# A change to a kernel

A Trainium2 kernel in Tile. Each change is traced through the code before it is run; then its result is given, and at the end why.

## The inputs

From the reference program:

~~~python
D_MODEL = 1024
BATCH = 1
SEQ = 1024
DEPTH = 1
CHUNK = 64
D_MIX = D_MODEL
POOL_W = D_MIX // 2
POOL_WINDOWS = (2, 4, 8, 16)
N_POOL = len(POOL_WINDOWS)
POOL_GROUP = POOL_W // N_POOL
ATT_W = D_MIX - POOL_W
N_HEADS = 8
HEAD_DIM = ATT_W // N_HEADS
LEFT_CHUNKS = 8
BAND = (LEFT_CHUNKS + 1) * CHUNK
MAX_REL = 128
N_REL = 2 * MAX_REL + 1
D_FF = 2816
CONV_K = 3
PLE_DIM = 256
IN_COLS = POOL_W + 3 * ATT_W
EPS = 1e-6
kernel_name = "hybrid_pool_chunkattn_convffn_ple"
_drawn_inputs = setup_inputs
def setup_inputs(seed: int = 0) -> dict:
    key = jax.random.key(seed)
    ks = jax.random.split(key, 20)
    f32 = jnp.float32
    nrm = lambda k, shape, s: (jax.random.normal(k, shape, f32) * s).astype(f32)
    return {
        "x": nrm(ks[0], (BATCH, SEQ, D_MODEL), 1.0),
        "p": nrm(ks[1], (DEPTH, BATCH, SEQ, PLE_DIM), 1.0),
        "norm_mix_g": 1.0 + nrm(ks[2], (DEPTH, D_MODEL), 0.02),
        "w_in": nrm(ks[3], (DEPTH, D_MODEL, IN_COLS), D_MODEL ** -0.5),
        "pool_w": nrm(ks[4], (DEPTH, N_POOL, POOL_GROUP, POOL_GROUP), POOL_GROUP ** -0.5),
        "pool_b": nrm(ks[5], (DEPTH, POOL_W), 0.01),
        "pool_scale": 1.0 + nrm(ks[6], (DEPTH, POOL_W), 0.1),
        "rel_bias": nrm(ks[7], (DEPTH, N_HEADS, N_REL), 0.5),
        "w_out": nrm(ks[8], (DEPTH, D_MIX, D_MODEL), 0.5 * D_MIX ** -0.5),
        "norm_ffn_g": 1.0 + nrm(ks[9], (DEPTH, D_MODEL), 0.02),
        "w_up": nrm(ks[10], (DEPTH, D_MODEL, 2 * D_FF), D_MODEL ** -0.5),
        "conv_w": nrm(ks[11], (DEPTH, CONV_K, D_FF), CONV_K ** -0.5),
        "conv_b": nrm(ks[12], (DEPTH, D_FF), 0.01),
        "w_down": nrm(ks[13], (DEPTH, D_FF, D_MODEL), 0.5 * D_FF ** -0.5),
        "norm_ple_g": 1.0 + nrm(ks[14], (DEPTH, D_MODEL), 0.02),
        "w_ple_gate": nrm(ks[15], (DEPTH, D_MODEL, D_MODEL), D_MODEL ** -0.5),
        "b_ple_gate": nrm(ks[16], (DEPTH, D_MODEL), 0.01),
        "w_ple": nrm(ks[17], (DEPTH, PLE_DIM, D_MODEL), 0.5 * PLE_DIM ** -0.5),
        "final_g": 1.0 + nrm(ks[18], (D_MODEL,), 0.02),
    }
def setup_inputs(seed=0):
    import zlib
    import numpy as np
    out = dict(_drawn_inputs(seed))
    spreads = {}
    factors = {'norm_mix_g': 8.0,
     'pool_b': 42.288,
     'rel_bias': 3.711,
     'norm_ffn_g': 6.795,
     'conv_b': 39.396,
     'norm_ple_g': 64.0,
     'b_ple_gate': 64.0,
     'final_g': 8.423,
     'p': 2.801,
     'w_ple_gate': 4.211,
     'w_ple': 2.81}
    for name, (base, spread) in spreads.items():
        noise = np.random.default_rng([zlib.crc32(name.encode()), seed]).standard_normal(out[name].shape)
        drawn = base * np.exp(spread * noise) if base else spread * noise
        out[name] = __import__('jax').numpy.asarray(drawn.astype(out[name].dtype))
    for name, factor in factors.items():
        out[name] = (out[name] * factor).astype(out[name].dtype)
    return out
~~~

## The kernel

This version passes the check below. Parts that the changes do not touch are left out, as marked.

~~~python
import numpy as np
import concourse.bass as bass
import concourse.tile as tile
from concourse import mybir
F32 = mybir.dt.float32
F32R = mybir.dt.float32r
AF = mybir.ActivationFunctionType
ALU = mybir.AluOpType
P = 128
SEQ = 1024
D = 1024
KT = D // P
NTOK = SEQ // P
N_HEADS = 8
HD = 64
BANDT = 5
# ... lines 17 to 23 left out
BIG = 3.0e38
# ... lines 25 to 28 left out
C_PS = C_PB + 4
C_GF = C_PS + 4
C_GP = C_GF + KT
# ... lines 32 to 34 left out
FORMS = {
    1: ((0, 0),),
    2: ((0, 1),),
    3: ((0, 1), (0, 0), (1, 0), (1, 1)),
    4: ((1, 1),),
    5: ((1, 1), (1, 0)),
    6: ((1, 1), (1, 0), (0, 0)),
    7: ((1, 0), (0, 0)),
}
DOWN_W = {1: ((0, 0),), 2: ((0, 1),), 5: ((1, 0), (1, 1)), 4: ((1, 1),), 6: ((0, 0),), 7: ((1, 0), (0, 0)), 3: ((0, 1),)}
DOWN_A = {1: ((0, 0),), 2: ((1, 0),), 5: ((0, 0), (0, 1)), 4: ((1, 0), (0, 0), (0, 1), (1, 1)), 6: ((1, 1),),
          7: ((0, 1), (1, 1)), 3: ((1, 1),)}
# ... lines 47 to 70 stand in the diff
          w_gate, w_ple, out):
    nc = tc.nc
    act, dve, pe, pool, sp = nc.scalar, nc.vector, nc.tensor, nc.gpsimd, nc.sync
    with tc.tile_pool(name="sb", bufs=1) as sb, \
            tc.tile_pool(name="ps", bufs=1, space=bass.MemoryType.PSUM) as pp, \
            tc.manual_schedule(engines={mybir.EngineType.PE}):
        vec = sb.tile([P, NVEC], F32, name="vec")
        small = sb.tile([P, 88], F32, name="small")
        R = sb.tile([P, 32768], F32R, name="R")
        F = sb.tile([P, 15488], F32, name="F")
        ident = sb.tile([P, P], F32, name="ident")
        PS = pp.tile([P, 8, 512], F32, name="PS")
# ... lines 83 to 85 left out
        def r(kb, n):
            if kb >= 128:
                return B[:, int((kb - 128) * KW):int((kb - 128) * KW) + n]
            return R[:, int(kb * KW):int(kb * KW) + n]
        def f(kb, n):
            return F[:, int(kb * KW):int(kb * KW) + n]
        def rv(ap):
            return ap.bitcast(F32)
        def mm3(ps, ahi, alo, bhi, blo, first, last, more=False):
            pe.matmul(ps, ahi, bhi, start=first, stop=False, skip_group_check=more)
            pe.matmul(ps, ahi, blo, start=False, stop=False, skip_group_check=more)
            pe.matmul(ps, alo, bhi, start=False, stop=last, skip_group_check=more)
        def split(src, hi, lo, pinned=False):
            both = (act.activation(hi, src, AF.Copy),
                    dve.tensor_tensor(lo, src, rv(hi), ALU.subtract))
            if pinned:
                for i in both:
                    tc.keep_in_program_order(i)
        mhalf = small[:, 0:1]
        pool.memset(mhalf, -0.5)
        pool.memset(ident, 0.0)
        pool.affine_select(out=ident, in_=ident, compare_op=ALU.not_equal, fill=1.0, base=0,
# ... lines 108 to 131 stand in the diff
        T1 = f(54.25, 272)
        T2 = f(55.3125, 272)
        otmp = f(56.375, 256)
        xraw = [f(22 + 4 * k, 1024) for k in range(KT)]
        wvraw = [f(12 + 2 * s, 512) for s in range(4)]
        ones = small[:, 76:77]
        dve.memset(ones, 1.0)
        rawo = [f(2 * s, 512) for s in range(4)]
        rawn = [0, 0]
        def load(src, n=1024):
            t = raw[rawn[0] % 2][:, 0:n]
            rawn[0] += 1
            sp.dma_start(t, src)
            return t
# ... lines 146 to 148 left out
        wv2 = [r(b, 2048).rearrange("p (k c) -> p k c", k=KT) for b in (120, 128)]
        VT0 = 3
        def v_mm(t, k, ps, wv):
            ts_ = slice((t % 4) * P, (t % 4 + 1) * P)
            mm3(ps, XTH[t // 4][:, k, ts_], XTL[t // 4][:, k, ts_], wv[0][:, k], wv[1][:, k],
# ... lines 154 to 166 left out
        dve.memset(rv(warm), 0.0)
        for _ in range(WARM):
            pe.matmul(PS[:, 7], warm[:, 0:P], warm, start=True, stop=True)
        blocks = {(0, 0): (0, 1), (0, 1): (1, 2), (1, 1): (2, 4), (3, 1): (4, 8)}
        def squared(k):
            act.activation(xraw[k], xraw[k], AF.Square)
            if k:
                dve.tensor_tensor(xraw[0], xraw[0], xraw[k], ALU.add)
        for k in range(KT):
            xs = xraw[k]
            for h in range(2):
# ... lines 178 to 180 left out
                if k % 2 and h:
                    sp.dma_start(wvraw[k // 2], w_v[0, :, (k - 1) * 256:(k + 1) * 256])
# ... lines 183 to 186 left out
            for h in range(2):
                xk = xs[:, h * 512:(h + 1) * 512]
                act.activation(XTH[h][:, k], xk, AF.Copy, scale=g)
                dve.scalar_tensor_tensor(XTL[h][:, k], xk, g, rv(XTH[h][:, k]), ALU.mult, ALU.subtract)
                if h == 0:
                    split(wq[:, k], w0h[:, k], w0l[:, k])
            if k % 2:
                wv = wvraw[k // 2].rearrange("p (k c) -> p k c", k=2)
                split(wv, wv1[0][:, k - 1:k + 1], wv1[1][:, k - 1:k + 1])
# ... lines 196 to 203 left out
        for t in range(NTOK):
            pe.matmul(PS[:, 7, t:t + 1], xraw[0][:, t * P:(t + 1) * P], ones, start=True, stop=True)
        dve.tensor_scalar(rstd_tok, PS[:, 7, 0:NTOK], 1.0 / D, EPS, ALU.mult, ALU.add)
        pool.tensor_tensor(rstd_tok, rstd_tok, mhalf.to_broadcast([P, NTOK]), ALU.pow)
        start_mm(KT - 1)
        start_v(KT - 1)
        def v_out(t, half, ps):
            s = rstd_tok[:, t:t + 1]
            pv = ps.rearrange("p (h c) -> p h c", h=4)
            hs = slice(4 * half, 4 * half + 4)
            hi, lo = V[:, t, hs, 0:HD], V[:, t, hs, HD:2 * HD]
            act.activation(hi, pv, AF.Copy, scale=s)
            dve.scalar_tensor_tensor(lo, pv, s, rv(hi), ALU.mult, ALU.subtract)
# ... lines 217 to 240 stand in the diff
                fn()
            del later[:n]
        def rstd_rows(h):
            for t in range(4):
                pe.transpose(PS[:, 7, t * P:(t + 1) * P], rstd_tok[:, 4 * h + t:4 * h + t + 1].to_broadcast([P, P]),
                             ident)
            act.activation(rstd_bc[:, h * 512:(h + 1) * 512], PS[:, 7], AF.Copy)
            for c in range(2):
                qk_out(c, h, PS[:, 2 * c + h])
        def v_tile(t):
            for k in range(KT):
                v_mm(t, k, v_ps(t), wv1)
        for t in range(VT0):
            v_out(t, 0, v_ps(t))
        for t in range(VT0, NTOK):
            if t < VT0 + 2:
# ... lines 257 to 341 stand in the diff
            for ks in (slice(0, 4), slice(4, 8)):
                act.activation(hi[:, ks], t[:, ks], AF.Copy)
                eng.tensor_tensor(lo[:, ks], t[:, ks], rv(hi[:, ks]), ALU.subtract)
            for h in range(2):
                bankn[0] += 1
                bank = bankn[0] % 2
# ... lines 348 to 367 stand in the diff
                    v_mm(t, k, PS[:, bank, 0:256], wv2)
                    if k % 2:
                        yield True
                with tc.high_priority(AHEAD):
# ... lines 372 to 386 stand in the diff
                n = HIST + 256
                u = U[:, g, q * 256:q * 256 + n]
                src, dst, m, lo_ = u, T1, 1, 0
                while m < win:
                    lo_ += m
                    later.append(lambda d=dst[:, lo_:n], x=src[:, lo_:n], y=src[:, lo_ - m:n - m]:
                                 eng.tensor_tensor(d, x, y, ALU.add))
                    src, dst = dst, (T2 if dst is T1 else T1)
                    m *= 2
                later.append(lambda q=q, u=u, src=src: pool_out(g, q, u, src, eng))
        def pool_out(g, q, u, src, eng):
            win, n, f0 = WINDOWS[g], HIST + 256, HIST
            if q == 0:
                f0 = HIST + win
                eng.tensor_tensor(src[:, HIST:f0], src[:, HIST:f0], cnt[:, 0:win], ALU.mult)
                eng.tensor_tensor(u[:, HIST:f0], src[:, HIST:f0], u[:, HIST:f0], ALU.subtract)
            if g >= 2:
                eng.tensor_tensor(src[:, f0:n], src[:, f0:n], cnt[:, win - 1:win].to_broadcast([P, n - f0]), ALU.mult)
                eng.tensor_tensor(u[:, f0:n], src[:, f0:n], u[:, f0:n], ALU.subtract)
            else:
                eng.scalar_tensor_tensor(u[:, f0:n], src[:, f0:n], 1.0 / win, u[:, f0:n], ALU.mult, ALU.subtract)
        def mix(g):
            if g == 2:
                t = load(pool_w, 512)
                split(t, pwh, pwl)
            yh, yl = ya[g % 2]
            a32 = a32s[g % 2]
            split(U[:, g, HIST:], yh, yl)
            for h in range(2):
                hs = slice(h * 512, (h + 1) * 512)
                ps = PS[:, 6 + h]
                gs = slice(g * P, (g + 1) * P)
                mm3(ps, pwh[:, gs], pwl[:, gs], yh[:, hs], yl[:, hs], True, True)
                act.activation(a32[:, hs], ps, AF.Identity, bias=pbs[:, g:g + 1],
                               scale=vec[:, C_PS + g:C_PS + g + 1])
                split(a32[:, hs], catp[h][:, g, 0], catp[h][:, g, 1])
        def out_weights(n, cs):
            for c in cs:
# ... lines 425 to 427 left out
                split(t.rearrange("p (d m) -> p d m", d=4), wo[n][:, :, c, 0], wo[n][:, :, c, 1])
        def out_mm(d, h, bank, cs, first, last):
            for i, c in enumerate(cs):
                cat = cato[h] if c >= 4 else catp[h]
                w_ = wo[d // 4][:, d % 4, c]
                mm3(PS[:, bank], w_[:, 0], w_[:, 1], cat[:, c % 4, 0], cat[:, c % 4, 1],
                    first and i == 0, last and i == len(cs) - 1)
        catp = [r(16 * h, 4096).rearrange("p (c x t) -> p c x t", c=4, x=2) for h in range(2)]
        cato = [r(64 + 16 * h, 4096).rearrange("p (c x t) -> p c x t", c=4, x=2) for h in range(2)]
        ya = [(r(144 + 8 * s, 1024), r(148 + 8 * s, 1024)) for s in range(2)]
        pwh, pwl = r(128, 512), r(130, 512)
        a32s = [f(8, 1024), f(12, 1024)]
        pbs = small[:, 72:76]
        dve.tensor_tensor(pbs, vec[:, C_PB:C_PB + 4], vec[:, C_PS:C_PS + 4], ALU.mult)
# ... lines 442 to 500 stand in the diff
            for c in range(4):
                with tc.high_priority(AHEAD):
                    split(o32[:, c, hs], cato[h][:, c, 0], cato[h][:, c, 1])
        HS = [slice(0, 512), slice(512, 1024)]
        H = [f(8 + 4 * d, 1024) for d in range(KT)]
        tmp = [f(b, 512) for b in (48, 52.25, 50, 54.25)]
        Gb = f(48, 2 + SEQ)
        Yb = f(52.25, 1024)
        stat = [small[:, b:b + 4] for b in (24, 28, 32, 36, 56, 60)]
        nst = [0]
        class Norm:
            def __init__(self, ts, acc, sq, ssq_bank, out_bank, whole=True):
                self.whole = whole
                self.ts, self.acc, self.sq, self.n = ts, acc, sq, 0
                self.nt = (ts.stop - ts.start) // P
# ... lines 516 to 520 left out
            def add(self, d, eng=dve):
                src = H[d][:, self.ts]
                self.q = self.sq[self.n % len(self.sq)]
                if self.n == 0:
                    act.activation(self.acc, src, AF.Square)
                else:
                    act.activation(self.q, src, AF.Square)
                    if self.n < KT - 1 or self.whole:
                        eng.tensor_tensor(self.acc, self.acc, self.q, ALU.add)
                self.n += 1
            def sums(self):
                for t in range(self.nt):
                    ts_ = slice(t * P, (t + 1) * P)
# ... lines 534 to 536 left out
                dve.tensor_scalar(self.s, self.ssq, 1.0 / D, EPS, ALU.mult, ALU.add)
                pool.tensor_tensor(self.s, self.s, mhalf.to_broadcast([P, self.nt]), ALU.pow)
            def rows(self, dst=None):
                for t in range(self.nt):
                    pe.transpose(self.out[:, t * P:(t + 1) * P], self.s[:, t:t + 1].to_broadcast([P, P]), ident)
                if dst is not None:
                    act.activation(dst, self.out, AF.Copy)
# ... lines 544 to 548 left out
        for z, d in enumerate(first_d):
# ... lines 550 to 556 left out
        tc.keep_in_program_order(act.activation(small[:, 2:3], mhalf, AF.Gelu))
        norm_a = Norm(HS[0], tmp[0], tmp[2:3], 6, 6)
        norm_b = Norm(HS[1], tmp[1], tmp[3:4], 6, 6, False)
        for z, d in enumerate(first_d):
            out_mm(d, 0, first_b[z], pooled, False, True)
            dve.tensor_tensor(H[d][:, HS[0]], H[d][:, HS[0]], PS[:, first_b[z]], ALU.add)
            norm_a.add(d)
        b_pool.__exit__(None, None, None)
        v_pool = tc.tile_pool(name="v", bufs=1)
        V = v_pool.__enter__().tile([P, SEQ], F32, name="V")
        t_pool = tc.tile_pool(name="b2", bufs=1)
        TB = t_pool.__enter__().tile([P, 7168], F32, name="TB")
        hn = [[V[:, n * 512:(n + 1) * 512] if n < 2 else TB[:, (n - 2) * 512:(n - 1) * 512]
# ... lines 570 to 573 left out
        def put(n, j, src):
            split(src, *forms[n][j])
# ... lines 576 to 585 left out
        for i, (fi, n) in enumerate(order):
# ... lines 587 to 594 left out
        def fetch(upto):
            while fetched[0] < len(loads) and loads[fetched[0]][0] < upto and not used[fetched[0] % len(rawu)]:
                _, owner, (v, z) = loads[fetched[0]]
# ... lines 598 to 603 left out
        def summed(to, a, b, op=ALU.add):
            return dve.tensor_tensor(rawu[to], rawu[a], rawu[b], op)
        def prepare(upto):
            while prepared[0] < min(upto, len(order)):
# ... lines 608 to 614 left out
                else:
# ... lines 616 to 624 left out
                    elif n == 7:
                        if fi > 1:
                            summed(a11, a21, a12)
                        summed(a21, a21, a22, ALU.subtract)
# ... lines 629 to 631 left out
                with tc.high_priority(AHEAD):
                    split(rawu[t].rearrange("p (k c) -> p k c", k=4), w_[:, 0], w_[:, 1])
                for q in done_with:
                    used[q] = False
        def product(bank, first):
# ... lines 637 to 640 left out
            for k in range(4):
                mm3(PS[:, bank], w_[:, 0, k], w_[:, 1, k], *form[k], first and k == 0, k == 3, not first)
            done[0] += 1
            prepare(i + 4)
        def weighted(h, d):
            act.activation(hn[h][d], H[d][:, HS[h]], AF.Copy, scale=vec[:, C_GF + d:C_GF + d + 1])
# ... lines 647 to 652 left out
        for z, d in enumerate((0, 4, 1, 5, 2, 6, 3, 7)):
            k = z // 2
            out_mm(d, 1, z % 6, range(8), True, True)
            dve.tensor_tensor(H[d][:, HS[1]], H[d][:, HS[1]], PS[:, z % 6], ALU.add)
            norm_b.add(d)
            weighted(1, d)
            if z == 0:
                norm_a.sums()
            if z == 1:
                norm_a.rows(rst[:, HS[0]])
            if d < 4:
                pool.tensor_tensor(part[k % 2], b11[k], b12[k], ALU.subtract)
                put(5, k, part[k % 2])
            else:
                dve.tensor_tensor(b12[k], b12[k], b22[k], ALU.subtract)
                dve.tensor_tensor(b11[k], b11[k], b12[k], ALU.subtract)
# ... lines 669 to 672 left out
            for j in {2: (0,), 4: (1,), 5: (2,), 7: (3,)}.get(z, ()):
                pool.tensor_tensor(b21[j], b21[j], b11[j], ALU.subtract)
# ... lines 675 to 680 left out
        def keep(dst, bank, scale=1.0):
            with tc.high_priority(AHEAD):
                act.activation(dst, PS[:, bank], AF.Copy, scale=scale)
        def seed(to, bank, scale=1.0):
            with tc.high_priority(AHEAD):
                act.activation(PS[:, to], PS[:, bank], AF.Copy, scale=scale)
        def step(fi, n):
# ... lines 688 to 699 left out
            elif n == 3:
                if fi == 0:
                    norm_b.rows(rst[:, HS[1]])
                dve.tensor_tensor(G2, PS[:, z], u2, ALU.subtract)
                dve.tensor_tensor(G2, G2, rst[:, HS[1]], ALU.mult)
                gate(fi, HS[1] if fi in halved else slice(0, SEQ))
            elif n == 7:
                if fi > 1:
                    seed(w, y)
                else:
                    keep(V[:, HS[0]], y)
                dve.tensor_tensor(V[:, HS[1]], PS[:, y], p5, ALU.subtract)
            elif n == 4:
                if fi > 1:
                    dve.tensor_tensor(V[:, HS[0]], PS[:, w], rst[:, HS[0]], ALU.mult)
                else:
                    dve.tensor_tensor(V[:, HS[0]], PS[:, w], V[:, HS[0]], ALU.add)
                    dve.tensor_tensor(V[:, HS[0]], V[:, HS[0]], rst[:, HS[0]], ALU.mult)
        def gate0(bank):
            dve.tensor_tensor(Gb[:, 2:2 + 512], PS[:, bank], rst[:, HS[0]], ALU.mult)
        def gate(fi, ts):
            a, b = ts.start, ts.stop
            y = Yb[:, ts]
            def cw(j):
                return vec[:, C_CW + j * NF + fi:C_CW + j * NF + fi + 1]
            act.activation(y, Gb[:, 2 + a:2 + b], AF.Identity, bias=vec[:, C_CB + fi:C_CB + fi + 1], scale=cw(2))
            dve.scalar_tensor_tensor(y, Gb[:, 1 + a:1 + b], cw(1), y, ALU.mult, ALU.add)
            dve.scalar_tensor_tensor(y, Gb[:, a:b], cw(0), y, ALU.mult, ALU.add)
            act.activation(y, y, AF.Gelu)
        def values_in(ts, negative=None):
            b = max(ts.start, 512)
            if ts.stop > b:
                dve.tensor_tensor(V[:, b:ts.stop], V[:, b:ts.stop], rst[:, b:ts.stop], ALU.mult)
            if negative is None:
                dve.tensor_tensor(Yb[:, ts], Yb[:, ts], V[:, ts], ALU.mult)
                return
            for h in range(2):
                if HS[h].stop <= ts.start or HS[h].start >= ts.stop:
                    continue
                y = Yb[:, HS[h]]
                if h == negative:
                    dve.scalar_tensor_tensor(y, y, -1.0, V[:, HS[h]], ALU.mult, ALU.mult)
                else:
                    dve.tensor_tensor(y, y, V[:, HS[h]], ALU.mult)
        def store(dst, ts=slice(0, SEQ)):
            split(Yb[:, ts], dst[:, ts], dst[:, 1024 + ts.start:1024 + ts.stop])
        step(0, 1)
        step(1, 1)
        norm_b.sums()
# ... lines 749 to 758 left out
        def down_mm(d, h, bank, ws, gs):
            for i in range(2):
                w_, a = ws[i], gs[i]
                mm3(PS[:, bank], w_[0][:, d * P:(d + 1) * P], w_[1][:, d * P:(d + 1) * P],
                    a[:, h * 512:(h + 1) * 512], a[:, 1024 + h * 512:1024 + (h + 1) * 512], i == 0, i == 1)
        def down_add(d, h, bank):
            dve.tensor_tensor(H[d][:, HS[h]], H[d][:, HS[h]], PS[:, bank], ALU.add)
        def up(fi, dst, hooks=None):
# ... lines 767 to 775 left out
            if isinstance(dst, int):
                for part in [HS[0:1], HS[1:2]] if fi == NF - 3 else [HS]:
                    values_in(slice(part[0].start, part[-1].stop), dst)
                    for ts in part:
                        written[0] = sp.dma_start(Yd[fi][:, ts], Yb[:, ts])
                        stored.add((fi, HS.index(ts)))
# ... lines 782 to 785 left out
            for ts in HS if fi % 2 else [slice(0, SEQ)]:
                values_in(ts)
                if dst is not None:
                    store(dst, ts)
        stored, written = set(), [None]
        raws, pairs = {}, {}
        split_done, asked = set(), set()
        def group_of(g):
            return range(4 * g, 4 * g + 4)
        def parts(side, g, n):
# ... lines 796 to 799 left out
        def sources(side, g, n):
            for j in range(2):
                if side == "w":
                    yield j, [w_down[group_of(g)[2 * k + j], :, i * 512:(i + 1) * 512] for i, k in parts(side, g, n)[0]]
                else:
                    yield j, [Yd[group_of(g)[2 * k + j]][:, HS[t]] for k, t in parts(side, g, n)[0]]
        def buffer(side, n):
            return "grow" if n in (5, 6, 3) else "one"
        def ask():
            if not raws:
                return
            for side in "wa":
                for kind in ("one", "grow"):
                    queue = todo_of[side, kind]
                    while queue:
                        g, n, before = queue[0]
                        if before is not None and (side,) + before not in split_done:
                            break
                        if side == "a" and not all((group_of(g)[2 * k + j], t) in stored for k, t in parts(side, g, n)[0] for j in range(2)):
                            break
                        queue.pop(0)
                        asked.add((side, g, n))
                        grown = parts(side, g, n)[1]
                        for j, srcs in sources(side, g, n):
                            t = raws[side, kind, j]
                            for z, src in enumerate(srcs):
                                if z or grown:
                                    pool.dma_start(t, src, accum_op=ALU.add)
                                else:
                                    sp.dma_start(t, src)
        todo_of = {}
        for side in "wa":
            for kind in ("one", "grow"):
                before, queue = None, []
                for g in range(5):
                    for n in DOWN_ORDER:
                        if buffer(side, n) == kind:
                            queue.append((g, n, (4, 4) if (side, g, n) == ("a", 4, 6) else before))
# ... lines 838 to 841 left out
        def split_next(pinned=False):
# ... lines 843 to 845 left out
            if not all((side, g, n) in asked for side in "wa"):
                return
            nsplit[0] += 1
            if (g, n) == (4, 4):
                pinned = True
                for j in range(2):
                    t = raws["a", "one", j]
                    tc.keep_in_program_order(dve.tensor_tensor(t, t, raws["a", "grow", j], ALU.add))
            for side in "wa":
                sign = -1.0 if side == "a" and n in NEGATIVE else 1.0
                for j in range(2):
                    t = raws[side, buffer(side, n), j]
                    hi, lo = pairs[side, j]
                    if sign > 0:
                        split(t, hi, lo, pinned)
                    else:
                        act.activation(hi, t, AF.Copy, scale=-1.0)
                        low = dve.scalar_tensor_tensor(lo, t, -1.0, rv(hi), ALU.mult, ALU.subtract)
                        if pinned:
                            tc.keep_in_program_order(low)
                split_done.add((side, g, n))
            ask()
        def down_next():
# ... lines 869 to 872 left out
            for d in range(4):
                for j in range(2):
                    (whi, wlo), (ahi, alo) = pairs["w", j], pairs["a", j]
                    ds_ = slice(d * P, (d + 1) * P)
# ... lines 877 to 879 left out
                dve.tensor_tensor(t, t, PS[:, 4 + d], ALU.subtract if n in (1, 5) else ALU.add)
# ... lines 881 to 883 left out
        def downs(fi, at):
            return {n: [down_next] for i, n in enumerate(steps[fi]) if i in at}
        for fi in range(4):
            up(fi, negative(fi))
            if fi == 0:
# ... lines 889 to 893 left out
                for s, side in enumerate("wa"):
                    for j in range(2):
                        p_ = spots[2 * s + j]
                        pairs[side, j] = p_[:, 0:512], p_[:, 512:1024]
                        for q, kind in enumerate(("one", "grow")):
# ... lines 899 to 902 left out
            if fi == 2:
                for d in range(4):
                    for a, b, op in ((H[4 + d][:, HS[0]], H[4 + d][:, HS[1]], ALU.subtract),
                                     (H[d][:, HS[1]], H[4 + d][:, HS[1]], ALU.add)):
# ... lines 907 to 909 left out
        places = [(1, 5), (2, 6), (3,), (0, 4)]
        for fi in range(4, NF - 3):
            up(fi, negative(fi), downs(fi, places[fi % 4]))
# ... lines 913 to 917 left out
        pt = [[(r(b, 512), r(b + 2, 512)) for b in (96 + 16 * h, 104 + 16 * h)] for h in range(2)]
# ... lines 919 to 921 left out
        pieces = [(pT[k, :, HS[0]], *pt[0][k]) for k in range(2)]
        for k in range(2):
            pieces += [(w_ple[k, :, ts], wp[k][0][:, ts], wp[k][1][:, ts]) for ts in HS]
        for z, fi in enumerate(last_f):
            pieces += [(w_down[fi, :, ts], wd2[z][0][:, ts], wd2[z][1][:, ts]) for ts in HS]
        pieces += [(pT[k, :, HS[1]], *pt[1][k]) for k in range(2)]
        npiece = [0]
        def late_pairs(n):
            for _ in range(n):
                src, hi, lo = pieces[npiece[0]]
                t = late[npiece[0]]
                npiece[0] += 1
                with tc.issue_after(newest[0].ins):
                    sp.dma_start(t, src)
                split(t, hi, lo, True)
# ... lines 937 to 945 left out
        po = [PO[:, 512 * n:512 * (n + 1)] for n in range(14)] + [V[:, 0:512], V[:, 512:1024]]
        for d in range(4):
            dve.tensor_tensor(H[4 + d][:, HS[0]], H[4 + d][:, HS[0]], H[4 + d][:, HS[1]], ALU.add)
# ... lines 949 to 953 left out
        def gate_weights(ks):
            for k in ks:
# ... lines 956 to 958 left out
                split(t, *wg[k])
# ... lines 960 to 962 left out
        def weighted2(h, k, src=None):
            hi, lo = hp[h][k]
            src, g = H[k][:, HS[h]] if src is None else src, vec[:, C_GP + k:C_GP + k + 1]
            act.activation(hi, src, AF.Copy, scale=g)
            dve.scalar_tensor_tensor(lo, src, g, rv(hi), ALU.mult, ALU.subtract)
        def normed2(k):
            t = f(44 + 2 * (k % 2), 512)
            dve.tensor_tensor(t, H[k][:, HS[1]], rst2[:, HS[1]], ALU.mult)
            weighted2(1, k, t)
        ple_banks = (0, 1, 2, 4, 5, 6, 7, 3)
        def ple_mm(h, d, bank):
            ds_ = slice(d * P, (d + 1) * P)
            for k in range(2):
                mm3(PS[:, bank], wp[k][0][:, ds_], wp[k][1][:, ds_], *pt[h][k], k == 0, k == 1)
# ... lines 977 to 995 left out
        def gate_mm(d, a, b, bank, amid=None):
            ds_ = slice(d * P, (d + 1) * P)
            ts_ = slice(a % 512, a % 512 + b - a)
            for k in range(KT):
                hi, lo = hp[a // 512][k]
# ... lines 1001 to 1004 left out
        def gate_out(d, a, b, bank, t):
            t, ps = t[:, 0:b - a], PS[:, bank, 0:b - a]
            if a < 512:
                dve.tensor_tensor(t, ps, rst2[:, a:b], ALU.mult)
                ps = t
# ... lines 1010 to 1079 left out
        for src, first in ((norm.acc, True), (norm.q, False)):
# ... lines 1081 to 1085 left out
        for z in range(2):
            zs = slice(z * 512, (z + 1) * 512)
            for t in range(2):
                o, ps = outs[t][:, zs], PS[:, turned[t][z]]
# ... lines 1090 to 1125 left out
def kernel(**inputs):
# ... lines 1127 to 1131 left out
    for name, a in data.items():
        arrays[f"in_{name}"] = a
        args.append(nc.dram_tensor(f"in_{name}", a.shape, mybir.dt.from_np(a.dtype), kind="ExternalInput").ap())
# ... lines 1135 to 1140 left out
~~~

## The check

Each version is built for the chip and then run in the instruction-level simulator with its race detector on. The run must end, and the outputs must be finite and agree with the reference within bounds. A version can fail by a data race, a semaphore race, a deadlock, NaN or inf, wrong values, a read of memory that it has not written, or a refusal by the build. The simulator fills memory that was never written with NaN and refuses most reads of bytes that still belong to an earlier tile. Tile gives a tile its slot at its first write; tiles of one tag take their slots in the order in which the code first writes them, while other ready work may be reordered; a deadlock over slots is found when the kernel is built.

## Change 1, to the kernel above

~~~diff
--- before.py
+++ after.py
@@ -47,24 +47,28 @@
 DOWN_ORDER = (1, 2, 5, 4, 6, 7, 3)
 GROWING_W, GROWING_A, NEGATIVE = (5, 6, 3), (5, 6), (2, 4, 7)
 OUT_ORDER = (4, 5, 6, 7, 0, 1, 2, 3)
-FILL = 164
-BASE = 2.0
-LATER = 3
-DRAIN = 4
+FILL = 180
+BASE = 3.0
+LATER = 8
 WARM = 8
 AHEAD = 60
-def key_tiles(i):
-    return min(i % NTOK + 1, BANDT) if 0 <= i < N_HEADS * NTOK else 0
+UNITS = [(c, ts) for c in range(N_HEADS // 2) for ts in [(0, 1)] + [(t,) for t in range(2, NTOK)]]
+NU = len(UNITS)
+PER = NU // (N_HEADS // 2)
+def key_tiles(u):
+    return sum(min(t + 1, BANDT) for t in UNITS[u][1]) if 0 <= u < NU else 0
+def window_keys(u):
+    t = UNITS[u][1][-1] if 0 <= u < NU else 0
+    return min(t + 1, 6) if t % 2 else 0
 def fill_room():
     vec_t, pe_t = [], []
-    for i in range(N_HEADS * NTOK):
-        a, b = key_tiles(i), key_tiles(i - 2)
-        vec_t.append(BASE + 0.2 * key_tiles(i - 3) + 0.13 * b)
-        pe_t.append(0.11 * a + 0.11 * b + (0.22 * (key_tiles(i - 5) + 1) if i % 2 and i >= 5 else 0.0))
+    for u in range(NU):
+        vec_t.append(BASE + 0.5 * key_tiles(u))
+        pe_t.append(0.4 + 0.18 * key_tiles(u) + 0.11 * key_tiles(u - 1) + 0.48 * window_keys(u - 1))
     lo, hi = 0.0, 10.0
     for _ in range(60):
         m = (lo + hi) / 2
-        room = [max(0.0, m * v - p) / 0.65 for v, p in zip(vec_t, pe_t)]
+        room = [max(0.0, m * v - p) / 0.68 for v, p in zip(vec_t, pe_t)]
         lo, hi = (m, hi) if sum(room) < FILL else (lo, m)
     return room
 def trunk(tc, xT, pT, vecs, w_qk0, w_in, w_v, bias, counts, pool_w, w_out, w_up, w_down,
@@ -108,24 +112,21 @@
                            pattern=[[-1, P]], channel_multiplier=1)
         act.activation(small[:, 1:2], mhalf, AF.Exp)
         rstd_tok = small[:, 8:16]
-        st = [small[:, 56 + 3 * i:59 + 3 * i] for i in range(3)]
-        sa = [small[:, b:b + 3] for b in (24, 27, 30, 33, 66, 69)]
+        st = [small[:, b:b + 3] for b in (24, 27, 30, 33, 56, 59, 62, 66)]
         cnt = small[:, 40:56]
         xh = [r(32 * h, 8192) for h in range(2)]
         XTH = [a[:, 0:4096].rearrange("p (k t) -> p k t", k=KT) for a in xh]
         XTL = [a[:, 4096:8192].rearrange("p (k t) -> p k t", k=KT) for a in xh]
         V = r(64, 8192).rearrange("p (k h c) -> p k h c", k=NTOK, h=N_HEADS)
-        stacks = []
-        for s in range(2):
-            base = r(96 + 12 * s, 3072).rearrange("p (a t) -> p a t", a=3)
-            stacks.append((base[:, 0], base[:, 1], base[:, 2]))
+        Q = [r(96 + 4 * x, 1024) for x in range(2)]
+        K = [[r(104 + 8 * s + 4 * x, 1024) for x in range(2)] for s in range(2)]
         wring = [(r(120 + 8 * s, 1024).rearrange("p (k c) -> p k c", k=KT),
                   r(124 + 8 * s, 1024).rearrange("p (k c) -> p k c", k=KT)) for s in range(2)]
         PT = [r(136 + 12 * s, 3072).rearrange("p (x k q) -> p x k q", x=2, k=6) for s in range(2)]
         raw = [f(4 * s, 1024) for s in range(2)]
         rstd_bc = f(8, 1024)
-        biasb = [f(12 + 2.5 * s, 640) for s in range(2)]
-        Sb = [f(b, 640) for b in (17, 19.5, 57.5)]
+        biasb = [f(b, 640) for b in (12, 14.5, 57.5)]
+        Sb = [f(b, 640) for b in (17, 19.5)]
         o32 = f(22, 4096).rearrange("p (h t) -> p h t", h=4)
         qk32 = [f(38 + 4 * s, 1024) for s in range(2)]
         U = f(38, 4 * (HIST + SEQ)).rearrange("p (g t) -> p g t", g=4)
@@ -217,24 +218,18 @@
         def qk_out(c, h, ps):
             hs = slice(h * 512, (h + 1) * 512)
             dve.tensor_tensor(qk32[c][:, hs], ps, rstd_bc[:, hs], ALU.mult)
-        def qk_stack(j):
-            Q1, K1, K2 = stacks[j]
-            a = slice(HD * j, HD * j + HD)
-            b = slice(HD * (1 - j), HD * (1 - j) + HD)
-            q, k = qk32[0], qk32[1]
-            todo = []
-            for h in range(2):
-                z = slice(h * 512, (h + 1) * 512)
-                todo += [
-                    lambda z=z: act.activation(Q1[a, z], q[a, z], AF.Copy, scale=-0.125),
-                    lambda z=z: dve.scalar_tensor_tensor(Q1[b, z], q[a, z], -0.125, rv(Q1[a, z]),
-                                                         ALU.mult, ALU.subtract),
-                    lambda z=z: act.activation(K2[a, z], k[a, z], AF.Copy),
-                    lambda z=z: dve.tensor_tensor(K2[b, z], k[a, z], rv(K2[a, z]), ALU.subtract),
-                    lambda z=z: act.activation(K1[b, z], k[a, z], AF.Copy),
-                    lambda z=z: dve.tensor_copy(K1[a, z], rv(K2[b, z])),
-                ]
-            return todo
+        laid = set()
+        def lay(c, x, h):
+            laid.add((c, x, h))
+            z = slice(h * 512, (h + 1) * 512)
+            src = qk32[x][:, z]
+            if x:
+                hi, lo = [a[:, z] for a in K[c % 2]]
+                return [lambda: act.activation(hi, src, AF.Copy),
+                        lambda: dve.tensor_tensor(lo, src, rv(hi), ALU.subtract)]
+            hi, lo = [a[:, z] for a in Q]
+            return [lambda: act.activation(hi, src, AF.Copy, scale=-0.125),
+                    lambda: dve.scalar_tensor_tensor(lo, src, -0.125, rv(hi), ALU.mult, ALU.subtract)]
         later = []
         def run_later(n):
             for fn in later[:n]:
@@ -257,85 +252,103 @@
                 rstd_rows(t - VT0)
             v_tile(t)
             v_out(t, 0, v_ps(t))
-        later += qk_stack(0)
+        for h in range(2):
+            for x in range(2):
+                later += lay(0, x, h)
         run_later(len(later))
-        later += qk_stack(1)
         for s in range(2):
             dve.memset(rv(PT[s][:, :, 0, P:2 * P]), 0.0)
             dve.memset(rv(PT[s][:, :, 5, 0:P]), 0.0)
         def load_bias(h):
-            b = biasb[h % 2]
+            b = biasb[h % 3]
             sp.dma_start(b, bias[h])
             act.activation(b, b, AF.Copy, scale=-1.0)
             pool.memset(b[0:64, 576:640], BIG)
             pool.memset(b[64:128, 0:64], BIG)
-        def keys(i):
-            t = i % NTOK
-            k0 = max(0, t - 4)
-            return i // NTOK, t, k0, t + 1 - k0
-        def scores(i):
-            h, t, k0, nk = keys(i)
-            Q1, K1, K2 = stacks[h % 2]
-            b = biasb[h % 2]
-            q = Q1[:, t * P:(t + 1) * P]
-            S = Sb[i % 3]
-            s_ = st[i % 3]
-            n, ki = nk * P, k0 * P
-            if nk == BANDT:
-                for z in range(2):
-                    ks = slice(ki + 320 * z, ki + 320 * z + 320)
-                    pe.matmul(PS[:, 4 + z, 0:320], q, K2[:, ks], start=True, stop=False)
-                    pe.matmul(PS[:, 4 + z, 0:320], q, K1[:, ks], start=False, stop=True)
+        def softmax(x, b, ps, S, s_):
+            n = S.shape[-1]
+            if len(ps.shape) == 3:
                 dve.tensor_tensor_reduce(
-                    S.rearrange("p (a b) -> p a b", a=2), PS[:, 4:6, 0:320],
+                    S.rearrange("p (a b) -> p a b", a=2), ps,
                     b.rearrange("p (a b) -> p a b", a=2), 1.0, BIG, ALU.add, ALU.min, s_[:, 0:1])
             else:
-                nn = max(n, 256)
-                z = 4 + t % 2
-                pe.matmul(PS[:, z, 0:nn], q, K2[:, ki:ki + nn], start=True, stop=False)
-                pe.matmul(PS[:, z, 0:nn], q, K1[:, ki:ki + nn], start=False, stop=True)
-                dve.tensor_tensor_reduce(S[:, 0:n], PS[:, z, 0:n], b[:, 640 - n:640],
-                                         1.0, BIG, ALU.add, ALU.min, s_[:, 0:1])
-            act.activation(S[:, 0:n], S[:, 0:n], AF.Exp, bias=s_[:, 0:1], scale=-1.0, accum_out=s_[:, 1:2])
+                dve.tensor_tensor_reduce(S, ps, b, 1.0, BIG, ALU.add, ALU.min, s_[:, 0:1])
+            act.activation(S, S, AF.Exp, bias=s_[:, 0:1], scale=-1.0, accum_out=s_[:, 1:2])
             dve.reciprocal(s_[:, 2:3], s_[:, 1:2])
-            if i % 3 == 0:
-                act.activation(S[:, 0:n], S[:, 0:n], AF.Copy, scale=s_[:, 2:3])
+            if x:
+                act.activation(S, S, AF.Copy, scale=s_[:, 2:3])
             else:
-                dve.tensor_scalar(S[:, 0:n], S[:, 0:n], s_[:, 2:3], None, ALU.mult)
-        def probs_t(i):
-            h, t, k0, nk = keys(i)
-            S = Sb[i % 3]
-            w = i // 2
-            pt = PT[w % 2]
-            pst = PS[:, 6:8].rearrange("p a b -> p (a b)")[:, 0:nk * P]
-            for j in range(nk):
-                pe.transpose(pst[:, j * P:(j + 1) * P], S[:, j * P:(j + 1) * P], ident)
-            pst = pst.rearrange("p (k q) -> p k q", k=nk)
-            i0 = k0 - (t // 2 * 2 - 4)
-            qs = slice(t % 2 * P, (t % 2 + 1) * P)
-            hi = pt[:, 0, i0:i0 + nk, qs]
-            lo = pt[:, 1, i0:i0 + nk, qs]
-            with tc.high_priority(AHEAD):
-                act.activation(hi, pst, AF.Copy)
-                dve.tensor_tensor(lo, pst, rv(hi), ALU.subtract)
-        def values(wi):
-            h, w = wi // 4, wi % 4
-            pt = PT[wi % 2]
+                dve.tensor_scalar(S, S, s_[:, 2:3], None, ALU.mult)
+        halves = [slice(HD * x, HD * x + HD) for x in range(2)]
+        def scores(u):
+            c, ts = UNITS[u]
+            Kh, Kl = K[c % 2]
+            todo = []
+            for z, t in enumerate(ts):
+                ki, nk = max(0, t - 4) * P, min(t + 1, BANDT)
+                n = nk * P
+                wide = n // 2 if nk > 3 else max(n, 256)
+                places = [[(4 + 2 * x + z if nk < 3 else 4 + x if nk == 3 else 4 + 2 * x + y)
+                           for y in range(2 if nk > 3 else 1)] for x in range(2)]
+                for i, (q, k) in enumerate(((Q[0], Kh), (Q[0], Kl), (Q[1], Kh))):
+                    for y in range(len(places[0])):
+                        for x in range(2):
+                            pe.matmul(PS[:, places[x][y], 0:wide], q[halves[x], t * P:(t + 1) * P],
+                                      k[halves[x], ki + y * wide:ki + (y + 1) * wide], start=i == 0, stop=i == 2,
+                                      tile_position=(HD * x, 0))
+                for x in range(2):
+                    p0 = places[x][0]
+                    ps = PS[:, p0:p0 + 2, 0:wide] if nk > 3 else PS[:, p0, 0:n]
+                    todo.append((x, biasb[(2 * c + x) % 3][:, 640 - n:640], ps, Sb[x][:, z * P:z * P + n],
+                                 st[(4 * u + 2 * z + x) % 8]))
+            return todo
+        def probs_t(u):
+            c, ts = UNITS[u]
+            total = key_tiles(u)
+            def place(x, m):
+                if total < 4:
+                    return (6, 320 + HD * m) if x else (2, HD * m)
+                return (4 + 2 * x, 320 + HD * m) if m < 3 else (2, P * x + HD * (m - 3))
+            todo = []
+            for x in range(2):
+                for m in range(total):
+                    bank, col = place(x, m)
+                    for y in range(2):
+                        pe.transpose(PS[:, bank + y, col:col + HD], Sb[x][halves[y], m * P:(m + 1) * P],
+                                     ident[halves[y], halves[y]], tile_position=(HD * y, 0))
+                m = 0
+                for t in ts:
+                    nk = min(t + 1, BANDT)
+                    i0 = max(0, t - 4) - (t // 2 * 2 - 4)
+                    parts = [(0, nk)] if total < 4 else [(0, 3), (3, nk)]
+                    for a, b in parts:
+                        bank, col = place(x, m + a)
+                        todo.append((x, t % 2 * P, i0 + a, i0 + b, PS[:, bank:bank + 2, col:col + HD * (b - a)]))
+                    m += nk
+            return todo
+        def probs_out(todo):
+            for x, q, a, b, ps in todo:
+                src = ps.rearrange("p a (k q) -> p a k q", q=HD)
+                hi, lo = [PT[x][:, y, a:b, q:q + P].rearrange("p k (a q) -> p a k q", a=2) for y in range(2)]
+                with tc.high_priority(AHEAD):
+                    act.activation(hi, src, AF.Copy)
+                    dve.tensor_tensor(lo, src, rv(hi), ALU.subtract)
+        def values(c_, w):
             ks = list(range(max(0, 2 * w - 4), 2 * w + 2))
-            O = PS[:, 2 + wi % 2, 0:256]
-            for n_, k in enumerate(ks):
-                idx = k - (2 * w - 4)
-                pe.matmul(O, V[:, k, h], pt[:, 0, idx], start=n_ == 0, stop=False)
-                pe.matmul(O, V[:, k, h], pt[:, 1, idx], start=False, stop=n_ == len(ks) - 1)
-            j = h % 2
-            a = slice(HD * j, HD * j + HD)
-            c = slice(HD * (1 - j), HD * (1 - j) + HD)
-            with tc.high_priority(AHEAD):
-                act.activation(otmp[a], O[c], AF.Copy)
-                dve.tensor_tensor(o32[a, h // 2, w * 256:(w + 1) * 256], O[a], otmp[a], ALU.add)
+            for j in range(2):
+                pt = PT[j]
+                O = PS[:, 2 + j, 256:512]
+                for n_, k in enumerate(ks):
+                    idx = k - (2 * w - 4)
+                    pe.matmul(O, V[:, k, 2 * c_ + j], pt[:, 0, idx], start=n_ == 0, stop=False)
+                    pe.matmul(O, V[:, k, 2 * c_ + j], pt[:, 1, idx], start=False, stop=n_ == len(ks) - 1)
+                a, c = halves[j], halves[1 - j]
+                with tc.high_priority(AHEAD):
+                    act.activation(otmp[a], O[c], AF.Copy)
+                    dve.tensor_tensor(o32[a, c_, w * 256:(w + 1) * 256], O[a], otmp[a], ALU.add)
         nw = [0]
         bankn = [0]
-        def project(ct, evac, heads=0, eng=dve):
+        def project(ct, evac, wait=None, eng=dve):
             hi, lo = wring[nw[0] % 2]
             nw[0] += 1
             t = load(w_in[ct]).rearrange("p (k c) -> p k c", k=KT)
@@ -348,20 +361,19 @@
                 for k in range(KT):
                     mm3(PS[:, bank], hi[:, k], lo[:, k], XTH[h][:, k], XTL[h][:, k], k == 0, k == KT - 1)
                     yield True
-                while stacked[0] < heads:
-                    yield False
-                if heads:
+                if wait:
+                    while not all((wait[0], x, h) in laid for x in wait[1]):
+                        yield False
                     run_later(len(later))
                 with tc.high_priority(AHEAD):
                     evac(h, PS[:, bank])
-        def qk_evac(p, c, h, ps):
-            qk_out(c, h, ps)
-        def project_v():
-            for z in range(2):
-                t = load(w_v[1, :, z * 1024:(z + 1) * 1024]).rearrange("p (k c) -> p k c", k=4)
-                for k in range(0, 4, 2):
-                    split(t[:, k:k + 2], wv2[0][:, 4 * z + k:4 * z + k + 2], wv2[1][:, 4 * z + k:4 * z + k + 2])
-            for t in range(NTOK):
+        def project_v(ts):
+            if ts[0] == 0:
+                for z in range(2):
+                    t = load(w_v[1, :, z * 1024:(z + 1) * 1024]).rearrange("p (k c) -> p k c", k=4)
+                    for k in range(0, 4, 2):
+                        split(t[:, k:k + 2], wv2[0][:, 4 * z + k:4 * z + k + 2], wv2[1][:, 4 * z + k:4 * z + k + 2])
+            for t in ts:
                 bankn[0] += 1
                 bank = bankn[0] % 2
                 for k in range(KT):
@@ -372,15 +384,17 @@
                     v_out(t, 1, PS[:, bank, 0:256])
                 v_ready.append(t)
         def project_qk(p):
-            for c in range(2):
-                yield from project(4 + 4 * c + p, lambda h, ps, c=c: qk_evac(p, c, h, ps), 2 * p)
-            qk_ready.add(p)
+            for x in (1, 0):
+                def evac(h, ps, x=x):
+                    qk_out(x, h, ps)
+                    qk_ready.append((p, x, h))
+                yield from project(4 + 4 * x + p, evac, (p - 1, (x,)))
         def project_u(g):
             def evac(h, ps):
                 hs = slice(h * 512, (h + 1) * 512)
                 dve.tensor_tensor(U[:, g, HIST + h * 512:HIST + (h + 1) * 512], ps, rstd_bc[:, hs], ALU.mult)
             pool.memset(U[:, g, 0:HIST], 0.0)
-            yield from project(g, evac)
+            yield from project(g, evac, (N_HEADS // 2 - 1, (0, 1)) if g < 2 else None)
             win = WINDOWS[g]
             eng = pool if g >= 2 else dve
             for q in (3, 2, 1, 0):
@@ -442,59 +456,59 @@
         wo = [r(b, 8192).rearrange("p (d c x m) -> p d c x m", d=4, c=8, x=2) for b in (32, 96)]
         def rest():
             yield from project_qk(1)
+            yield from project_v(range(4))
             yield from project_qk(2)
-            yield from project_v()
+            yield from project_v(range(4, 8))
             yield from project_qk(3)
             yield from project_u(2)
             yield from project_u(3)
             yield from project_u(0)
             yield from project_u(1)
-        qk_ready, v_ready = set(), []
+        qk_ready, v_ready = [], []
         fill = rest()
-        NI = N_HEADS * NTOK
         credit = 0.0
         room = fill_room()
-        stacked = [2]
-        def stack_up(i):
-            while stacked[0] < N_HEADS and stacked[0] // 2 in qk_ready and i >= (stacked[0] - 1) * NTOK - 1:
-                later.extend(qk_stack(stacked[0] % 2))
-                stacked[0] += 1
-        load_bias(0)
-        for i in range(NI + 3):
-            if i < NI:
-                h, t, k0, nk = keys(i)
-                if t == 0:
-                    while stacked[0] <= h:
+        def lay_due(u):
+            for c, x, h in list(qk_ready):
+                if u >= (c - 1) * PER + (0 if x else PER - 1 if h else 2):
+                    qk_ready.remove((c, x, h))
+                    later.extend(lay(c, x, h))
+        for h in range(3):
+            load_bias(h)
+        for u in range(NU + 1):
+            turned_ = []
+            if u < NU:
+                c, ts = UNITS[u]
+                for h in range(2 if ts[-1] > 3 else 1):
+                    while not all((c, x, h) in laid for x in range(2)):
                         next(fill)
-                        stack_up(i - 1)
-                    if h:
-                        run_later(len(later))
-                    if h + 1 < N_HEADS:
-                        load_bias(h + 1)
-                scores(i)
-                stack_up(i)
-                credit += room[i]
+                        lay_due(u - 1)
+                run_later(len(later)) if ts[0] in (0, 4) else None
+            if u:
+                turned_ = probs_t(u - 1)
+            sums = scores(u) if u < NU else []
+            probs_out(turned_)
+            for todo in sums:
+                softmax(*todo)
+            if u < NU:
+                if u % PER == PER - 1:
+                    for h in (2 * c + 3, 2 * c + 4):
+                        if h < N_HEADS:
+                            load_bias(h)
+                lay_due(u)
+                credit += room[u]
+                while credit >= 1 and next(fill, True) is not False:
+                    credit -= 1
+                    lay_due(u)
             else:
-                credit += DRAIN
-            due = 2 <= i < NI + 2
-            n_ = int(credit)
-            for z in range(n_):
-                if due and z >= n_ // 2:
-                    probs_t(i - 2)
-                    due = False
-                if next(fill, True) is False:
-                    break
-                credit -= 1
-            if due:
-                probs_t(i - 2)
+                for _ in fill:
+                    pass
             run_later(LATER)
-            if i >= 5 and i % 2 == 1:
-                while (i - 5) // 8 >= 4 and len(v_ready) < (i - 5) % 8 + 2:
+            if u and UNITS[u - 1][1][-1] % 2:
+                c, ts = UNITS[u - 1]
+                while c >= 2 and len(v_ready) < ts[-1] + 1:
                     next(fill)
-                values((i - 5) // 2)
-        values(NI // 2 - 1)
-        for _ in fill:
-            pass
+                values(c, ts[-1] // 2)
         run_later(len(later))
         for h in range(2):
             hs = slice(h * 512, (h + 1) * 512)
~~~

### Trace

1. Hunk by hunk.
- Constants: FILL 180, BASE 3.0, LATER 8; UNITS has 4 pairs times 7 units, so NU=28 and PER=7.
- Tiles: `st` becomes eight slots; `Q` is single at r(96), r(100); `K` has two slots at 104..120; `biasb` has three buffers, `Sb` two.
- `lay` replaces `qk_stack`. `scores` and `probs_t` use 64-row tiles over banks 2 to 7; `values` uses columns 256:512 of banks 2 and 3.
- `project` waits on `laid`; `project_v` takes a token range and loads weights only for `ts[0] == 0`.
- `rest` becomes qk(1), v(0..3), qk(2), v(4..7), qk(3), u(2), u(3), u(0), u(1). The main loop is rewritten around units.

2. Space and slots. F holds 15488 floats, 60.5 KiB. `biasb[2]` at 57.5 with 640 floats ends at 60. `otmp` runs from 56.375 to 57.375, so no overlap. The `st` slot at 66 ends at column 69, before `pbs` at 72. `K` ends at 104+8+4+4=120, where `wring` starts. This holds.

3. Does `Q`, single-buffered, get overwritten while still in use? `lay_due` holds (c,0,0) until `u >= (c-1)*PER + 2` and (c,0,1) until PER-1. For c=1 the first half may be laid at u=2, after `scores(2)`, which is t=3, the last reader of columns 0:512. The second half comes at u=6, after t=7. `K[c % 2]` was last read by pair c-2. Closed by the offsets 2 and PER-1.

4. Are the laid lambdas emitted before the scores that need them? At ts[0] of 0 or 4 the loop runs `run_later(len(later))`. Units up to t=3 read only keys and queries below 512; t=4 reads key columns 0:640 and flushes first. Closed.

5. Score shapes. For (0,1): z=0 has n=128, wide 256, banks 4 and 6; z=1 has n=256, banks 5 and 7. For t=2: n=384, banks 4 and 5. For t=7: n=640, wide 320, banks 4,5 and 6,7. `Sb` columns for (0,1) are 0:128 and 128:384, which matches m=0, 1, 2 in `probs_t`. The three products are Qhi·Khi, Qhi·Klo, Qlo·Khi, a complete split product without lo·lo.

6. Transposes. Input is 64 partitions by 128 and output 128 by 64 into bank+y. With total 3, x=1 takes columns 320+64m, ending at 512. With total 5, m<3 sits in banks 4+2x at 320 to 512 and m=3,4 in bank 2 at 128x. The values accumulate at 256:512 of banks 2 and 3. The copy `"p k (a q) -> p a k q"` restores query order. `PT[x]` is now one per head of the pair; index 5 of the first query half and index 0 of the second are never written after the memsets (even t writes i0..4, odd t 1..5 or narrower). These agree.

7. Could row tiles collide in a bank? Bank 6 gets transposes from row tile 0 (x=1, y=0), then scores of x=1 from row tile 64. The Trainium skill's PSUM page warns that different row tiles may not access one bank at the same time and leaves the synchronization to software. Within one `scores` call the two row tiles use disjoint banks, and within `probs_t` y fixes both row and bank parity. The crossing in bank 6 is only between the two calls, with other PE instructions in between in many units. It stays possible, not certain.

8. Does `project_u(0)` zero live q data? `pool.memset(U[:, g, 0:HIST], 0.0)` hits 38 KiB, the start of `qk32[0]`, before any wait. Yields before it: 96 (qk) + 32 (v) + 32 (u) = 160. With the printed `fill_room`, m is about 1.386; cumulative room is about 48.8 at u=6, 92.5 at u=13, 136 at u=20 and 160 near u=25. (3,0,0) is laid from u=16 once ready, near 120 yields, and the flush at ts[0] of 0 or 4 runs it. So the memset comes later. Closed by those counts.

9. Can the forced `next(fill)` loops spin? qk(3) ends at about 128 yields, before u=21 at 136; qk(2) at 80, before u=14. The waits of qk(3) need (2,0,1), due u>=13, and qk(3) starts at 96, about u=15. No endless False.

10. Who owns the V weights between the two `project_v` calls? `wv2 = [r(b, 2048) ... for b in (120, 128)]` covers 120..128 and 128..136. `wring` is `r(120 + 8 * s, 1024)` and `r(124 + 8 * s, 1024)`: slot 0 covers 120..124 and 124..128, slot 1 covers 128..132 and 132..136. The bytes are identical.

11. Run it. qk(1) takes wring 0 and 1. v(0..3) loads and splits `w_v[1]` into `wv2`, over both slots, and computes tiles 0 to 3 correctly. qk(2) calls `project` twice; `hi, lo = wring[nw[0] % 2]` takes slots 0 and 1, and `act.activation(hi[:, ks], ...)` with the subtract into `lo` fills all 16 KiB with K and Q weights of pair 2. Then v(4..7) has `ts[0]` equal to 4, so `if ts[0] == 0` skips the load.

12. Its `v_mm(t, k, PS[:, bank, 0:256], wv2)` therefore reads projection weights: `wv2[0]` holds the hi and lo parts of the K weights and `wv2[1]` those of the Q weights, in the wrong shape. `v_out(t, 1, ...)` stores this in `V[:, 4..7, 4..7]`. Previously `project_v` ran all eight tiles straight after its load. Tile orders the overlapping accesses in program order, so this is no race, and every byte is written and finite.

13. Reach: heads 4 to 7 read V of tokens 512 to 1023 in `values` for c=2 and 3, feeding `o32` and then the residual for the second half of the tokens. These values are unrelated to the true ones and of ordinary size, far outside a tolerance that a hi/lo split serves.

14. Weighing: the overwritten V weights are certain on every schedule and give finite wrong results. The row-tile crossing of step 7 is only possible. The forecast is wrong values, from `project_v(range(4, 8))` using `wv2` after `project_qk(2)` has refilled the same bytes.

Verdict before the run: it gives wrong values (chance of passing: 3 in 100).

### Result

The version failed with a data race.

~~~text
PsumBankConflict: PSUM bank conflict (core 0): PE WRITE(PS_68) and the earlier PE WRITE(PS_68) both use PSUM bank 6, partitions 0-31, and nothing orders them: the earlier instruction is PE instruction #400 and engine PE is only synchronized with PE instructions through #389. PSUM collision: two Tensor Engine matmuls from different row tiles (stationary operands at SBUF partitions 0 and 64, tiling mode 64x128) write the same PSUM bank quadrant (partitions 0-127 and 0-127) without ordering. The PE array runs different row tiles of one tiling mode concurrently; on trn2 this is NRT error 1004 (PSUM_COLLISION) at 4 or more fp32 columns per matmul and silently wrong sums at 1-2 columns.
Prior Instruction I-670 :  PE Matmult out=[dt.float32@PS_68_set+3520:[[4096, 128], [1, 64]]] in=[dt.float32@ident_67_set:[[128, 64], [1, 64]], dt.float32@F_66_set+5248:[[15488, 64], [1, 128]]] start_tensor_calc=True stop_tensor_calc=True is_transpose=True tile_size=(64, 128) tile_position=(0, 0) 
Current Instruction I-673 :  PE Matmult out=[dt.float32@PS_68_set+3072:[[4096, 128], [1, 256]]] in=[dt.float32r@R_65_set+2123776:[[32768, 64], [1, 256]], dt.float32r@R_65_set+2122112:[[32768, 64], [1, 128]]] start_tensor_calc=True stop_tensor_calc=False tile_size=(64, 128) tile_position=(64, 0) 
~~~

## Trying a fix

Step 7 found this crossing: I-670 is the row tile 0 transpose, I-673 the row tile 64 score, both in bank 6. Bank 5 crosses likewise. Scores need bank parity equal to `x`, as transposes have with `y`. Steps 10 to 12's overwritten `wv2` also needs reloading.

~~~diff
--- before.py
+++ after.py
@@ -289,5 +289,5 @@
                 n = nk * P
                 wide = n // 2 if nk > 3 else max(n, 256)
-                places = [[(4 + 2 * x + z if nk < 3 else 4 + x if nk == 3 else 4 + 2 * x + y)
+                places = [[4 + x + 2 * (z if nk < 3 else y)
                            for y in range(2 if nk > 3 else 1)] for x in range(2)]
                 for i, (q, k) in enumerate(((Q[0], Kh), (Q[0], Kl), (Q[1], Kh))):
@@ -299,5 +299,6 @@
                 for x in range(2):
                     p0 = places[x][0]
-                    ps = PS[:, p0:p0 + 2, 0:wide] if nk > 3 else PS[:, p0, 0:n]
+                    pair = PS[:, 4:8, 0:wide].rearrange("p (a b) n -> p b a n", b=2)
+                    ps = pair[:, x] if nk > 3 else PS[:, p0, 0:n]
                     todo.append((x, biasb[(2 * c + x) % 3][:, 640 - n:640], ps, Sb[x][:, z * P:z * P + n],
                                  st[(4 * u + 2 * z + x) % 8]))
@@ -369,9 +370,8 @@
                     evac(h, PS[:, bank])
         def project_v(ts):
-            if ts[0] == 0:
-                for z in range(2):
-                    t = load(w_v[1, :, z * 1024:(z + 1) * 1024]).rearrange("p (k c) -> p k c", k=4)
-                    for k in range(0, 4, 2):
-                        split(t[:, k:k + 2], wv2[0][:, 4 * z + k:4 * z + k + 2], wv2[1][:, 4 * z + k:4 * z + k + 2])
+            for z in range(2):
+                t = load(w_v[1, :, z * 1024:(z + 1) * 1024]).rearrange("p (k c) -> p k c", k=4)
+                for k in range(0, 4, 2):
+                    split(t[:, k:k + 2], wv2[0][:, 4 * z + k:4 * z + k + 2], wv2[1][:, 4 * z + k:4 * z + k + 2])
             for t in ts:
                 bankn[0] += 1
~~~

Row tile 0 now writes only banks 2, 4 and 6, and row tile 64 only 3, 5 and 7. Column ranges stay disjoint: the 384-column score keeps banks 4 and 5, while the preceding transposes use 2, 3, 6 and 7. Reloading restores the V weights before tiles 4 to 7, with no extra yields. The remaining risks are the two-bank strided read and a fault hidden behind the race; a pass is likely. Chance of passing: 77 in 100.

The patched version passed the check.

The run confirms that the patched version ends without a race and within bounds; it was not run on a chip. Parity placement cures the crossing in banks 5 and 6 and keeps the 64-row tiles. The reload follows from the code, but no run tested it alone. It costs a second transfer and split of `w_v[1]`, which the change had meant to load once. No other place to mend shows in the printed lines.

## Why change 1 failed

Two row tiles of one tiling mode may not write the same quadrant of one bank unordered, by the message and the Trainium skill's PSUM page; disjoint columns do not help. Before the change, scores and transposes spanned all 128 rows, so queue order sufficed. A chip could raise the error too: that page measured 1004 from four columns up, and these writes have 64 and 256. Second rule: weights sharing bytes with a refilled ring need reloading before use.

The trace in hindsight. Step 7 named the right bank and row tiles, then weakened the finding: "with other PE instructions in between in many units. It stays possible, not certain." It assumed that intervening instructions separate the pair and never counted them. Step 5 ran (0,1), t=2 and t=7 but skipped t=3, where only two instructions stand between the two writes of bank 6. Tile gives two TensorE instructions queue order only, which is not enough across row tiles. Step 14 therefore called only possible the fault that the check reported, and forecast wrong values instead.

The V-weight fault of steps 10 to 13 recounts correctly from the code: `project_qk(2)` refills both `wring` slots, and `project_v(range(4, 8))` skips the load. No run shows it, since the check stopped earlier on the race, and the patched version mends the race by the bank parity and this fault by loading in each `project_v` call.

To carry over. When matmuls or transposes are moved to 64-row tiles, list for each PSUM bank the row tile of every consecutive writer across adjacent calls, for each shape of the loop. Two row tiles of one tiling mode that write the same quadrant of one bank, with nothing that orders the two writes beyond the queue, are a fault, whatever the columns.
